# A change to a kernel

A Trainium2 kernel in Tile. Each change is traced through the code before it is run; then its result is given, and at the end why.

## The inputs

From the reference program:

~~~python
D_MODEL = 2048
BATCH = 1
SEQ = 512
DEPTH = 1
CHUNK = 64
Q_BLOCK = 2 * CHUNK
MIX_WIDTH = D_MODEL
ATTN_WIDTH = MIX_WIDTH // 2
ATTN_HEADS = 8
ATTN_HEAD_DIM = ATTN_WIDTH // ATTN_HEADS
LRU_WIDTH = MIX_WIDTH - ATTN_WIDTH
LRU_BLOCKS = 8
LRU_BLOCK_DIM = LRU_WIDTH // LRU_BLOCKS
CONV_WIDTH = 4
LRU_C = 8.0
OFF_Q = 0
OFF_K = OFF_Q + ATTN_WIDTH
OFF_V = OFF_K + ATTN_WIDTH
OFF_F = OFF_V + ATTN_WIDTH
OFF_LX = OFF_F + ATTN_HEADS
OFF_LY = OFF_LX + LRU_WIDTH
IN_COLS = OFF_LY + LRU_WIDTH
PEER_HEADS = 8
PEER_N_KEYS = 128
PEER_N_EXPERTS = PEER_N_KEYS * PEER_N_KEYS
PEER_QUERY_DIM = 256
PEER_HALF = PEER_QUERY_DIM // 2
PEER_TOPK = 16
PEER_TOKEN_BLOCK = 128
N_ADA = 6
EPS = 1e-6
kernel_name = 'hymba_fox_rglru_peer_adaln'
_drawn_inputs = setup_inputs
def setup_inputs(seed: int = 0) -> dict:
    key = jax.random.key(seed)
    ks = jax.random.split(key, 26)
    f32 = jnp.float32
    L, D = DEPTH, D_MODEL
    def nrm(k, shape, scale):
        return jax.random.normal(k, shape, f32) * scale
    a0 = jax.random.uniform(ks[12], (L, LRU_WIDTH), f32, 0.9, 0.999) ** (1.0 / LRU_C)
    return {
        'x': nrm(ks[0], (BATCH, SEQ, D), 1.0),
        'c': nrm(ks[1], (BATCH, D), 1.0),
        'w_ada': nrm(ks[2], (L, D, N_ADA * D), 0.5 * D ** -0.5),
        'b_ada': nrm(ks[3], (L, N_ADA * D), 0.01),
        'g_mix': 1.0 + nrm(ks[4], (L, D), 0.05),
        'w_in': nrm(ks[5], (L, D, IN_COLS), D ** -0.5),
        'b_f': jax.random.uniform(ks[6], (L, ATTN_HEADS), f32, 1.0, 4.0),
        'conv_w': nrm(ks[7], (L, CONV_WIDTH, LRU_WIDTH), CONV_WIDTH ** -0.5),
        'conv_b': nrm(ks[8], (L, LRU_WIDTH), 0.01),
        'lru_w_a': nrm(ks[9], (L, LRU_BLOCKS, LRU_BLOCK_DIM, LRU_BLOCK_DIM), LRU_BLOCK_DIM ** -0.5),
        'lru_b_a': nrm(ks[10], (L, LRU_WIDTH), 0.01),
        'lru_w_x': nrm(ks[11], (L, LRU_BLOCKS, LRU_BLOCK_DIM, LRU_BLOCK_DIM), LRU_BLOCK_DIM ** -0.5),
        'lru_b_x': nrm(ks[13], (L, LRU_WIDTH), 0.01),
        'lru_lambda': jnp.log(a0) - jnp.log1p(-a0),
        'g_attn_out': 1.0 + nrm(ks[14], (L, ATTN_WIDTH), 0.05),
        'g_lru_out': 1.0 + nrm(ks[15], (L, LRU_WIDTH), 0.05),
        'w_out': nrm(ks[16], (L, MIX_WIDTH, D), MIX_WIDTH ** -0.5),
        'g_ffn': 1.0 + nrm(ks[17], (L, D), 0.05),
        'peer_w_q': nrm(ks[18], (L, D, PEER_HEADS * PEER_QUERY_DIM), D ** -0.5),
        'peer_k1': nrm(ks[19], (L, PEER_HEADS, PEER_N_KEYS, PEER_HALF), PEER_HALF ** -0.5),
        'peer_k2': nrm(ks[20], (L, PEER_HEADS, PEER_N_KEYS, PEER_HALF), PEER_HALF ** -0.5),
        'peer_u': nrm(ks[21], (L, PEER_N_EXPERTS, D), D ** -0.5),
        'peer_v': nrm(ks[22], (L, PEER_N_EXPERTS, D), 1.0),
        'g_final': 1.0 + nrm(ks[23], (D,), 0.05),
    }
def setup_inputs(seed=0):
    import zlib
    import numpy as np
    out = dict(_drawn_inputs(seed))
    spreads = {}
    factors = {'conv_b': 3.893,
     'lru_b_a': 39.652,
     'lru_b_x': 8.0,
     'g_attn_out': 2.847,
     'g_lru_out': 2.672}
    for name, (base, spread) in spreads.items():
        noise = np.random.default_rng([zlib.crc32(name.encode()), seed]).standard_normal(out[name].shape)
        drawn = base * np.exp(spread * noise) if base else spread * noise
        out[name] = __import__('jax').numpy.asarray(drawn.astype(out[name].dtype))
    for name, factor in factors.items():
        out[name] = (out[name] * factor).astype(out[name].dtype)
    return out
~~~

## The kernel

This version passes the check below. Parts that the changes do not touch are left out, as marked.

~~~python
import math
from contextlib import ExitStack
import concourse.bass as bass
import concourse.tile as tile
from concourse import mybir
from concourse._compat import with_exitstack
F32 = mybir.dt.float32
F32R = mybir.dt.float32r
BF = mybir.dt.bfloat16
I32 = mybir.dt.int32
U32 = mybir.dt.uint32
AF = mybir.ActivationFunctionType
OP = mybir.AluOpType
AX = mybir.AxisListType
PSUM = bass.MemoryType.PSUM
DRAM = bass.MemoryType.DRAM
S, D, H = 512, 2048, 8
NT = S // 128
KC = D // 128
EPS = 1e-6
NB = 128
C = 8
# ... lines 23 to 29 stand in the diff
COLS = [("b_ada", 96), ("g_mix", 16), ("g_ffn", 16), ("g_attn_out", 8), ("g_lru_out", 8),
        ("conv_w", 32), ("conv_b", 8), ("lru_b_a", 8), ("lru_b_x", 8), ("lru_lambda", 8)]
COFF = {}
NCOL = 0
for _n, _w in COLS:
    COFF[_n] = NCOL
    NCOL += _w
# ... lines 37 to 44 stand in the diff
    V, A, PE, G = nc.vector, nc.scalar, nc.tensor, nc.gpsimd
    def pool(stack, name, bufs=1, **kw):
        return stack.enter_context(tc.tile_pool(name=name, bufs=bufs, reuse_waits="tile", **kw))
    const = pool(ctx, "const")
    raw = pool(ctx, "raw", 4)
    hl = pool(ctx, "hl", 3)
    dram = ctx.enter_context(tc.tile_pool(name="dram", bufs=1, space=DRAM))
    cols = const.tile([128, NCOL], F32, name="cols")
    nc.scalar.dma_start(cols, a["cols"])
    def col(n, i):
        return cols[:, COFF[n] + i:COFF[n] + i + 1]
    jp = const.tile([128, 128], I32, name="jp")
    G.iota(jp, pattern=[[1, 128]], base=0, channel_multiplier=-1)
    ident = const.tile([128, 128], F32, name="ident")
    V.tensor_scalar(ident, jp, 0.0, None, op0=OP.is_equal)
    identb = const.tile([128, 128], BF, name="identb")
    V.tensor_scalar(identb, jp, 0.0, None, op0=OP.is_equal)
    maskb = const.tile([128, 128], BF, name="maskb")
    V.tensor_scalar(maskb, jp, 0.0, -1e30, op0=OP.is_gt, op1=OP.mult)
    iota = const.tile([128, 128], F32, name="iota")
    G.iota(iota, pattern=[[1, 128]], base=0, channel_multiplier=0, allow_small_or_imprecise_dtypes=True)
    eps = const.tile([128, 1], F32, name="eps")
    V.memset(eps, EPS)
    ones = const.tile([128, 128], F32, name="ones")
    V.memset(ones, 1.0)
    def hilo(hi, lo, src):
        A.copy(hi, src)
        V.tensor_tensor(out=lo, in0=src, in1=hi, op=OP.subtract)
    def stream(src, n=1024):
        r = raw.tile([128, 1024], F32, name="raw")
        nc.sync.dma_start(r[:, :n], src)
        hi = hl.tile([128, 1024], F32R, name="shi")
        lo = hl.tile([128, 1024], F32R, name="slo")
        hilo(hi[:, :n], lo[:, :n], r[:, :n])
        return hi, lo
    def three(ah, al, bh, bl):
        return ((ah, bh), (ah, bl), (al, bh))
    def rstd(pool, ss, n, scale):
        v = pool.tile([128, 16], F32, name="rs", tag="rs", bufs=4)[:, :n]
        A.activation(v, ss, AF.Sqrt, bias=eps, scale=scale)
        V.reciprocal(v, v)
        return v
    mod = const.tile([128, 6, 16], F32, name="mod")
    b_ada = cols[:, COFF["b_ada"]:COFF["b_ada"] + 96].rearrange("p (s k) -> p s k", s=6)
    gsc = {0: const.tile([128, 16], F32, name="gs1"), 3: const.tile([128, 16], F32, name="gs2")}
    acc = const.tile([128, 6, 16, 2], F32, name="acc")
# ... lines 91 to 96 stand in the diff
    def htile():
        return ([hp.tile([128, S], F32R, name="hh", tag=f"hh{k}") for k in range(KC)],
# ... lines 99 to 111 stand in the diff
                                   op0=OP.mult, op1=OP.mult, accum_out=acc[:, s, k, half:half + 1])
        V.scalar_tensor_tensor(out=mod[:, s, k:k + 1], in0=acc[:, s, k, 0:1], scalar=acc[:, s, k, 1:2],
                               in1=b_ada[:, s, k:k + 1], op0=OP.add, op1=OP.add)
        if s in (1, 4):
            g = col("g_mix" if s == 1 else "g_ffn", k)
            V.scalar_tensor_tensor(out=gsc[s - 1][:, k:k + 1], in0=mod[:, s, k:k + 1], scalar=1.0, in1=g,
                                   op0=OP.add, op1=OP.mult)
    late_ada = [(s, k) for s in (2, 4, 3, 5) for k in range(16)]
    def some_ada(n):
# ... lines 121 to 130 stand in the diff
    nc.scalar.dma_start(wfr, a["w_f"])
# ... lines 132 to 140 stand in the diff
            xt = pro.tile([128, D], F32, name="xt", bufs=2)
            for half in range(2):
                nc.scalar.dma_start(xt[:, half * 1024:half * 1024 + 1024], a["x"][ts, half * 1024:half * 1024 + 1024])
            junk = pro.tile([128, D], BF, name="junk")
            ss = pro.tile([128, 1], F32, name="ss", bufs=4)
            A.activation(junk, xt, AF.Square, accum_out=ss)
# ... lines 147 to 158 stand in the diff
            ada(1, k)
            ada(0, k)
            A.activation(xT[:, k], xT[:, k], AF.Identity, bias=mod[:, 0, k:k + 1], scale=gsc[0][:, k:k + 1])
            A.copy(hh[k], xT[:, k])
            V.tensor_tensor(out=hlo[k], in0=xT[:, k], in1=hh[k], op=OP.subtract)
            wh, wl = stream(a["w_pro"][k], PRO * 128)
            for i, (l, r) in enumerate(three(wfh, wfl, hh[k], hlo[k])):
                PE.matmul(pf[:8], l[:, k * 8:k * 8 + 8], r, start=(k == 0 and i == 0), stop=(k == KC - 1 and i == 2))
            for j in range(PRO):
# ... lines 168 to 176 stand in the diff
    def whilo(src):
        hi, lo = wt(F32R), wt(F32R)
        hilo(hi, lo, src)
        return hi, lo
    def log1p_exp(y, p, n):
        mx = wt()[:p, :n]
        V.tensor_scalar(mx, y, 0.0, None, op0=OP.max)
        e = wt()[:p, :n]
        V.scalar_tensor_tensor(out=e, in0=mx, scalar=-2.0, in1=y, op0=OP.mult, op1=OP.add)
        A.activation(e, e, AF.Exp)
        d = wt()[:p, :n]
        V.tensor_scalar(d, e, 2.0, None, op0=OP.add)
        V.reciprocal(d, d)
        V.tensor_tensor(out=e, in0=e, in1=d, op=OP.mult)
        V.tensor_tensor(out=d, in0=e, in1=e, op=OP.mult)
        q = wt()[:p, :n]
        V.tensor_scalar(q, d, 1.0 / 15, None, op0=OP.mult)
        for k in (13, 11, 9, 7, 5, 3):
            V.scalar_tensor_tensor(out=q, in0=q, scalar=1.0 / k, in1=d, op0=OP.add, op1=OP.mult)
# ... lines 196 to 203 stand in the diff
            early[j] = wt()
# ... lines 205 to 216 stand in the diff
    sel = mc.tile([8, 8], F32R, name="sel")
    V.tensor_copy(sel, ident[:8, :8])
    nlam = wt()[:, :8]
    V.tensor_scalar(nlam, cols[:, COFF["lru_lambda"]:COFF["lru_lambda"] + 8], -1.0, None, op0=OP.mult)
    spl = log1p_exp(nlam, 128, 8)
    lp = mc.tile([128, 2, 8], F32, name="lp")
# ... lines 223 to 229 stand in the diff
            for k8 in range(8):
                k = half * 8 + k8
                for i, (l, r) in enumerate(three(wh, wl, hh[k], hlo[k])):
                    PE.matmul(p, l[:, k8 * 128:k8 * 128 + 128], r, start=(k == 0 and i == 0),
                              stop=(k == KC - 1 and i == 2))
        return p
    scale = 128 ** -0.5
    sq = {}
    def square_sum(g, t):
        s = wt()
        A.activation(s, t, AF.Square)
        if g in sq:
            V.tensor_tensor(out=sq[g], in0=sq[g], in1=s, op=OP.add)
        else:
            sq[g] = mc.tile([128, 512], F32, name=f"sq{g}")
            V.tensor_copy(sq[g], s)
    mg = {}
    def head_kq(h):
        if 3 * h < PRO:
            return early[3 * h], early[3 * h + 1]
        k = whilo(proj(3 * h))
        some_ada(1)
        q = whilo(proj(3 * h + 1))
        some_ada(1)
        return k, q
    def head_v(h):
        if 3 * h < PRO:
            return early[3 * h + 2]
        vT = wt()
# ... lines 259 to 261 left out
    def softmax(h, kq):
        (kh, kl), (qh, ql) = kq
        P = []
# ... lines 265 to 268 left out
        for i in (3, 2, 1, 0):
            L = (i + 1) * 128
            sl = slice(i * 128, L)
# ... lines 272 to 278 left out
            st = wk.tile([128, 4], F32, name="st", tag="st", bufs=8)
# ... lines 280 to 287 left out
    def attend(h, P, vT):
# ... lines 289 to 291 left out
        vh, vl = whilo(p)
        po = bank()
        pieces = []
        for grp in ((0,), (1, 3), (2,)):
# ... lines 296 to 298 left out
            for k in grp:
                for i in range(k, NT):
                    PE.transpose(pt[:, off + (i - k) * 128:off + (i - k) * 128 + 128],
                                 P[i][:, k * 128:k * 128 + 128], ident)
                here.append((k, off))
                off += (NT - k) * 128
            ph, pl = wt(F32R), wt(F32R)
            hilo(ph[:, :off], pl[:, :off], pt[:, :off])
            pieces += [(k, o, ph, pl) for k, o in here]
        for m, (k, o, ph, pl) in enumerate(pieces):
            c0 = k * 128
            for n, (l, r) in enumerate(three(vh, vl, ph, pl)):
                PE.matmul(po[:, c0:], l[:, c0:c0 + 128], r[:, o:o + S - c0], start=(m == 0 and n == 0),
                          stop=(m == NT - 1 and n == 2))
        mg[h] = mp.tile([128, S], F32, name="mg", tag="m")
        A.copy(mg[h], po)
        square_sum(0, mg[h])
    prev = None
    for h in range(H):
        kq = head_kq(h)
        if prev is not None:
            attend(*prev)
        P = softmax(h, kq)
        prev = (h, P, head_v(h))
    def lru_a(b):
        gr = wk.tile([128, 256], F32, name="gr", tag="gr", bufs=1)
# ... lines 325 to 331 stand in the diff
        for j in (2, 1, 0):
            s = 3 - j
            V.scalar_tensor_tensor(out=xc[:, s:], in0=lx[:, :S - s], scalar=cw[j], in1=xc[:, s:],
                                   op0=OP.mult, op1=OP.add)
        some_ada(1)
        return xc, whilo(xc), gw
    def lru_gate(b, xc, xhl, gw):
        gp = []
        for g in range(2):
            p = bank()
            for n, (l, r) in enumerate(three(gw[:, g * 128:g * 128 + 128], gw[:, 256 + g * 128:384 + g * 128], *xhl)):
                PE.matmul(p, l, r, start=(n == 0), stop=(n == 2))
            gp.append(p)
        r_, i_ = wt(), wt()
        A.activation(r_, gp[0], AF.Sigmoid, bias=col("lru_b_a", b))
        A.activation(i_, gp[1], AF.Sigmoid, bias=col("lru_b_x", b))
        V.tensor_tensor(out=i_, in0=i_, in1=xc, op=OP.mult)
        th = wt()
        A.activation(th, r_, AF.Tanh, scale=lp[:, 0, b:b + 1])
        A.activation(r_, r_, AF.Exp, scale=lp[:, 1, b:b + 1])
        a2 = wt()
        A.activation(a2, r_, AF.Square)
        V.scalar_tensor_tensor(out=th, in0=a2, scalar=1.0, in1=th, op0=OP.add, op1=OP.mult)
        A.activation(th, th, AF.Sqrt)
        V.tensor_tensor(out=th, in0=th, in1=i_, op=OP.mult)
        hs = wt()
        V.tensor_tensor_scan(hs, r_, th, 0.0, op0=OP.mult, op1=OP.add)
        return hs
    def lru_out(b, hs, ly):
        ge = wt()
        A.activation(ge, ly, AF.Gelu_apprx_tanh)
# ... lines 363 to 390 stand in the diff
            for k in range(4):
                PE.transpose(p[:, k * 128:k * 128 + 128],
                             mod[:, s, q * 4 + k:q * 4 + k + 1].to_broadcast([128, 128]), ident)
            A.copy(tiles[q], p)
        return tiles
    some_ada(max(0, len(late_ada) - 16))
    ga1 = row_bcast([wt() for _ in range(4)], 2, bank)
# ... lines 398 to 404 stand in the diff
                k = k2 * 2 + j
                sl = slice(j * 512, j * 512 + 512)
                for t in range(NT):
                    ts = slice(t * 128, t * 128 + 128)
                    for i, (l, r) in enumerate(((mh[k], wh), (mh[k], wl), (ml[k], wh))):
                        PE.matmul(po[t], l[:, ts], r[:, sl], start=(k == 0 and i == 0), stop=(k == KC - 1 and i == 2))
            if q < 3:
                some_ada(1)
        for t in range(NT):
            xr = wt()
            nc.sync.dma_start(xr, a["x"][t * 128:t * 128 + 128, q * 512:q * 512 + 512])
            m = mp.tile([128, 512], F32, name="x1", tag="m")
            x1[t, q] = m
            V.tensor_tensor(out=m, in0=po[t], in1=ga1[q], op=OP.mult)
            V.tensor_tensor(out=m, in0=m, in1=xr, op=OP.add)
            nc.sync.dma_start(xspill[t, q], m)
            A.activation(xr, m, AF.Square, accum_out=ssq[:, t, q:q + 1])
    s4 = const.tile([128, NT], F32, name="s4")
# ... lines 423 to 439 stand in the diff
            for t in range(NT):
                w = wk2.tile([128, 512], F32, name="w2", tag="w2")
                V.tensor_scalar(w, x1[t, q], r4[:, t:t + 1], None, op0=OP.mult)
                xs.append(w)
            pr = bank()
            for k4 in range(4):
                k = q * 4 + k4
                p = bank()
                for t in range(NT):
# ... lines 449 to 461 stand in the diff
        s2 = pool.tile([128, n], F32, name=nm, bufs=2)
        V.match_replace(s2, vals[:, 0:8], src, -3e38)
        V.max(vals[:, 8:16], s2)
        V.max_index(idx[:, 8:16], vals[:, 8:16], s2)
    def topk_tiles(pool, n):
        return (pool.tile([128, 2, H, 16], F32, name="v12", bufs=n), pool.tile([128, 2, H, 16], U32, name="i12", bufs=n),
                pool.tile([128, H, 16], F32, name="vs", bufs=n), pool.tile([128, H, 16], U32, name="ic", bufs=n))
    def topk(pool, tt, h, s1, s2):
        v12, i12, vs, ic = tt
        top16(pool, v12[:, 0, h], i12[:, 0, h], s1, 128, "mr")
        top16(pool, v12[:, 1, h], i12[:, 1, h], s2, 128, "mr")
        cd = pool.tile([128, 16, 16], F32, name="cd", bufs=2)
        V.tensor_tensor(out=cd, in0=v12[:, 0, h, :, None].to_broadcast([128, 16, 16]),
                        in1=v12[:, 1, h, None, :].to_broadcast([128, 16, 16]), op=OP.add)
        top16(pool, vs[:, h], ic[:, h], cd.rearrange("p a b -> p (a b)"), 256, "mr2")
    io16 = iota[:, None, :16]
    def decode(pool, tt):
# ... lines 479 to 488 left out
        for half in range(2):
            eq = pool.tile([128, H * 16, 16], F32, name="eq")
            V.tensor_tensor(out=eq, in0=abf[:, half, :, None].to_broadcast([128, H * 16, 16]),
                            in1=io16.to_broadcast([128, H * 16, 16]), op=OP.is_equal)
            eq4 = eq.rearrange("p (h k) m -> p h k m", h=H)
            V.tensor_tensor(out=eq4, in0=eq4, in1=idf[:, half, :, None, :].to_broadcast([128, H, 16, 16]), op=OP.mult)
            V.tensor_reduce(se[:, half], eq4, axis=AX.X, op=OP.add)
        wv = pool.tile([128, H, 16], F32, name="wv")
        V.tensor_tensor(out=wv, in0=vs, in1=vs[:, :, 0:1].to_broadcast([128, H, 16]), op=OP.subtract)
        A.activation(wv, wv, AF.Exp)
        sm = pool.tile([128, H], F32, name="sm")
        V.tensor_reduce(sm, wv, axis=AX.X, op=OP.add)
        V.reciprocal(sm, sm)
        V.tensor_tensor(out=wv, in0=wv, in1=sm[:, :, None].to_broadcast([128, H, 16]), op=OP.mult)
        return se, wv
    tk = ExitStack()
    tp = pool(tk, "tp")
    tts = [topk_tiles(tp, ND) for t in range(ND)]
    for h in range(H):
        kr = tp.tile([128, 256], F32, name="kr", bufs=2)
        nc.sync.dma_start(kr, a["k12"][h])
        kh = tp.tile([128, 256], F32R, name="kh", bufs=2)
        kl = tp.tile([128, 256], F32R, name="kl", bufs=2)
# ... lines 512 to 527 stand in the diff
            p = bank()
            c0 = half * 128
            for t in range(NT):
                ts = slice(t * 128, t * 128 + 128)
                for i, (l, r) in enumerate(three(qh, ql, kh, kl)):
                    PE.matmul(p[:, ts], l[:, ts], r[:, c0:c0 + 128], start=(i == 0), stop=(i == 2))
            s = tp.tile([128, S], F32, name=f"sc{half}", bufs=2)
            A.copy(s, p)
            nc.sync.dma_start(sspill[:, half, h], s[:, :128])
            sc.append(s)
# ... lines 538 to 547 stand in the diff
                k = half * 8 + k8
                for i, (l, r) in enumerate(three(uh, ul, dh[k], dl[k])):
                    PE.matmul(p[:, :NDT], l[:, k8 * 128:k8 * 128 + 128], r, start=(k == 0 and i == 0),
                              stop=(k == KC - 1 and i == 2))
        ge = gelu_pool.tile([128, NDT], F32, name="ge")
        A.activation(ge, p[:, :NDT], AF.Gelu_apprx_tanh)
# ... lines 554 to 560 stand in the diff
        o = otp.tile([128, 3, 128], F32, name="oT", bufs=ND)
        for i, src in enumerate((se[:, 0], se[:, 1], wv)):
# ... lines 563 to 578 stand in the diff
                V.tensor_tensor(out=o1, in0=iota[:, None, :].to_broadcast([128, 4, 128]),
                                in1=oT[t][:, 0, t0:t0 + 4, None].to_broadcast([128, 4, 128]), op=OP.is_equal)
                for j in range(4):
                    tt = t0 + j
                    o2 = dz.tile([128, 128], F32, name="o2", bufs=6)
                    V.tensor_scalar(o2, iota, oT[t][:, 1, tt:tt + 1], oT[t][:, 2, tt:tt + 1], op0=OP.is_equal, op1=OP.mult)
# ... lines 585 to 603 stand in the diff
            nc.sync.dma_start(ge, gspill[b])
        else:
# ... lines 606 to 612 stand in the diff
        gh = gp.tile([128, NDT], F32R, name="gh")
        gl = gp.tile([128, NDT], F32R, name="gl")
# ... lines 615 to 621 stand in the diff
                gh, gl = GG[c * C + b2 * 2 + j]
                sl = slice(j * 512, j * 512 + 512)
                for t in range(ND):
                    ts = slice(t * 128, t * 128 + 128)
                    for i, (l, r) in enumerate(((gh, vh), (gh, vl), (gl, vh))):
                        PE.matmul(ys[t], l[:, ts], r[:, sl], start=(b2 == 0 and j == 0 and i == 0),
                                  stop=(b2 == C // 2 - 1 and j == 1 and i == 2))
                side.send(None)
        for t in range(ND):
            dst = y[:, t, q * 512:q * 512 + 512]
            if c == 0:
                V.tensor_copy(dst, ys[t])
# ... lines 634 to 639 stand in the diff
        with tc.tile_pool(name="tp0", bufs=1, reuse_waits="tile") as tp0:
            tt = topk_tiles(tp0, 1)
            yield
            for h in range(H):
                s12 = tp0.tile([128, 2, 128], F32, name="s12", bufs=2)
                nc.sync.dma_start(s12, sspill[:, :, h])
                topk(tp0, tt, h, s12[:, 0], s12[:, 1])
                yield
                yield
            se, wv = decode(tp0, tt)
            V.tensor_copy(ew, wv.rearrange("p h k -> p (h k)"))
            V.scalar_tensor_tensor(out=ei, in0=se[:, 0].rearrange("p h k -> p (h k)"), scalar=128.0,
# ... lines 652 to 657 stand in the diff
            r = gb.tile([128, D], F32, name="gr")
            G.indirect_dma_start(out=r, out_offset=None, in_=src,
                                 in_offset=bass.IndirectOffsetOnAxis(ap=ei[:, j:j + 1], axis=0))
            return r
        n = H * 16 // SG
        for g in range(n + 1):
            for s in range(SG):
                if g < n:
                    j = g * SG + s
                    r = fetch(a["u_rows"], j)
                    V.scalar_tensor_tensor(out=r, in0=r, scalar=1.0, in1=hrow, op0=OP.mult, op1=OP.mult,
                                           accum_out=dots[:, j:j + 1])
                    yield
                if g > 0:
                    j = (g - 1) * SG + s
                    r = fetch(a["v_rows"], j)
                    V.scalar_tensor_tensor(out=y0, in0=r, scalar=dots[:, j:j + 1], in1=y0, op0=OP.mult, op1=OP.add)
                    yield
            if g < n:
                sl = slice(g * SG, g * SG + SG)
                A.activation(dots[:, sl], dots[:, sl], AF.Gelu_apprx_tanh)
                V.tensor_tensor(out=dots[:, sl], in0=dots[:, sl], in1=ew[:, sl], op=OP.mult)
        while True:
            yield
    side0 = side_work()
    NSIDE = 1 + 2 * H + 1 + 2 * H * 16 + 8
    NPUMP = (NB // C - 1) * 4 * C
    class Side:
        def __init__(self):
            self.k = 0
            self.n = 0
        def send(self, _):
            self.k += 1
            while self.n * NPUMP < self.k * NSIDE:
                next(side0)
# ... lines 693 to 725 stand in the diff
    c = np.ascontiguousarray
    w_in = np.asarray(i["w_in"])[0]
    blocks = np.concatenate([w_in[:, :3072], w_in[:, 3080:]], axis=1).reshape(2, 8, 128, 40, 128)
    blocks = blocks[:, :, :, W_ORDER, :]
    pro = blocks[:, :, :, :PRO, :].reshape(16, 128, PRO * 128)
    rest = blocks[:, :, :, PRO:, :].transpose(3, 0, 2, 1, 4).reshape(40 - PRO, 2, 128, 1024)
    w_f = w_in[:, 3072:3080].reshape(16, 128, 8).transpose(1, 0, 2).reshape(128, 128)
    k12 = np.concatenate([np.asarray(i["peer_k1"])[0][:, None], np.asarray(i["peer_k2"])[0][:, None]], axis=1)
    k12 = k12.transpose(0, 3, 1, 2).reshape(8, 128, 256)
    wg = np.concatenate([np.asarray(i["lru_w_a"])[0][:, None], np.asarray(i["lru_w_x"])[0][:, None]], axis=1)
    wg = wg.transpose(0, 2, 1, 3).reshape(8, 128, 256)
    return {
        "cols": c(np.concatenate([colm(np.asarray(i[n])[0]) for n, _ in COLS], axis=1)),
# ... lines 739 to 741 left out
        "w_pro": c(pro),
        "w_in": c(rest),
        "w_f": c(w_f),
        "b_f": c(np.asarray(i["b_f"]).reshape(8, 1)),
# ... lines 746 to 750 left out
        "peer_v": c(np.asarray(i["peer_v"])[0].reshape(NB // 2, 2, 128, 4, 512).transpose(0, 3, 2, 1, 4).reshape(NB // 2, 4, 128, 1024)),
        "u_rows": c(np.asarray(i["peer_u"])[0]),
        "v_rows": c(np.asarray(i["peer_v"])[0]),
# ... lines 754 to 767 left out
~~~

## The check

Each version is built for the chip and then run in the instruction-level simulator with its race detector on. The run must end, and the outputs must be finite and agree with the reference within bounds. A version can fail by a data race, a semaphore race, a deadlock, NaN or inf, wrong values, a read of memory that it has not written, or a refusal by the build. The simulator fills memory that was never written with NaN and refuses most reads of bytes that still belong to an earlier tile. Tile gives a tile its slot at its first write; tiles of one tag take their slots in the order in which the code first writes them, while other ready work may be reordered; a deadlock over slots is found when the kernel is built.

## Change 1, to the kernel above

~~~diff
--- before.py
+++ after.py
@@ -23,7 +23,7 @@
 PRO = 6
 ND = 3
 NDT = ND * 128
-NPRE = 20
+NPRE = 40
 GBUF = 12
 GEB = 4
 GB = 3
@@ -37,8 +37,13 @@
 W_ORDER = []
 for _h in range(8):
     W_ORDER += [8 + _h, _h, 16 + _h]
-for _b in range(8):
-    W_ORDER += [24 + _b, 32 + _b]
+W_LRU = [24]
+for _b in range(1, 8):
+    W_LRU += [24 + _b, 32 + _b - 1]
+W_LRU.append(39)
+LX_AT = [W_LRU.index(24 + _b) for _b in range(8)]
+LY_AT = [W_LRU.index(32 + _b) for _b in range(8)]
+W_ORDER += W_LRU
 @with_exitstack
 def program(ctx: ExitStack, tc: tile.TileContext, a):
     nc = tc.nc
@@ -91,6 +96,7 @@
     wstage = dram.tile([ND, NB, 128, 128], F32, name="wd")
     xspill = dram.tile([NT, 4, 128, 512], F32, name="xspill")
     gspill = dram.tile([NPRE, 128, NDT], F32, name="gspill")
+    hspill = dram.tile([128, D], F32, name="hspill")
     sspill = dram.tile([128, 2, H, 128], F32, name="sspill")
     hps = ExitStack()
     hp = pool(hps, "hp", side="right")
@@ -99,13 +105,13 @@
                 [hp.tile([128, S], F32R, name="hlo", tag=f"hl{k}") for k in range(KC)])
     mix = ExitStack()
     silp = pool(mix, "silp")
-    araw = pool(mix, "araw", 3)
     sil = silp.tile([128, D], F32, name="sil")
     nc.scalar.dma_start(sil, bass.AP(tensor=a["c"].tensor, offset=a["c"].offset, ap=[[0, 128], [1, D]]))
     A.activation(sil, sil, AF.Silu)
+    araw, pro_pool = [None], [None]
     def ada(s, k):
         for half in range(2):
-            r = araw.tile([128, 1024], F32, name="araw")
+            r = araw[0].tile([128, 1024], F32, name="araw", bufs=7 if araw[0] is pro_pool[0] else None)
             n0 = (s * 16 + k) * 128
             nc.sync.dma_start(r, a["w_ada"][n0:n0 + 128, half * 1024:half * 1024 + 1024])
             V.scalar_tensor_tensor(out=r, in0=r, scalar=1.0, in1=sil[:, half * 1024:half * 1024 + 1024],
@@ -121,10 +127,11 @@
         for _ in range(n):
             if late_ada:
                 ada(*late_ada.pop(0))
-    pss = ExitStack()
-    ps = pool(pss, "ps", 8, space=PSUM)
+    ps = pool(ctx, "ps", 6, space=PSUM)
     def bank():
         return ps.tile([128, 512], F32, name="ps", tag="ps")
+    def pbank():
+        return ps.tile([128, 512], F32, name="pj", tag="pj", bufs=2)
     hh, hlo = htile()
     pacc = {}
     wfr = const.tile([128, 128], F32, name="wfr")
@@ -132,9 +139,10 @@
     wfh = const.tile([128, 128], F32R, name="wfh")
     wfl = const.tile([128, 128], F32R, name="wfl")
     hilo(wfh, wfl, wfr)
-    bf_col = const.tile([8, 1], F32, name="bf")
-    nc.scalar.dma_start(bf_col, a["b_f"])
+    bf_row = const.tile([128, 8], F32, name="bf")
+    nc.scalar.dma_start(bf_row, bass.AP(tensor=a["b_f"].tensor, offset=a["b_f"].offset, ap=[[0, 128], [1, 8]]))
     with tc.tile_pool(name="pro", bufs=1, reuse_waits="tile") as pro:
+        araw[0] = pro_pool[0] = pro
         xT = pro.tile([128, KC, S], F32, name="xT")
         for t in range(NT):
             ts = slice(t * 128, t * 128 + 128)
@@ -147,12 +155,12 @@
             r = rstd(pro, ss, 1, 1.0 / D)
             A.activation(xt, xt, AF.Copy, scale=r)
             for k4 in range(4):
-                p = bank()
+                p = pbank()
                 for k in range(4):
                     kk = k4 * 4 + k
                     PE.transpose(p[:, k * 128:k * 128 + 128], xt[:, kk * 128:kk * 128 + 128], ident)
                 A.copy(xT[:, k4 * 4:k4 * 4 + 4, ts], p.rearrange("p (k t) -> p k t", k=4))
-        pf = bank()
+        pf = pbank()
         for j in range(PRO):
             pacc[j] = bank()
         for k in range(KC):
@@ -168,9 +176,10 @@
                 for i, (l, r) in enumerate(three(wh, wl, hh[k], hlo[k])):
                     PE.matmul(pacc[j], l[:, j * 128:j * 128 + 128], r, start=(k == 0 and i == 0),
                               stop=(k == KC - 1 and i == 2))
+    araw[0] = pool(mix, "araw", 3)
     mp = pool(mix, "mp", 16)
     work = ExitStack()
-    wk = pool(work, "wk", 18)
+    wk = pool(work, "wk", 17)
     mc = pool(work, "mc")
     def wt(dt=F32):
         return wk.tile([128, 512], dt, name="w" if dt == F32 else "wr", tag="w")
@@ -196,8 +205,6 @@
         V.scalar_tensor_tensor(out=q, in0=q, scalar=1.0, in1=e, op0=OP.add, op1=OP.mult)
         V.scalar_tensor_tensor(out=q, in0=q, scalar=2.0, in1=mx, op0=OP.mult, op1=OP.add)
         return q
-    ny = wt()[:8]
-    V.tensor_scalar(ny, pf[:8], bf_col, -1.0, op0=OP.add, op1=OP.mult)
     early = {}
     for j in range(PRO):
         if j % 3 == 2:
@@ -205,12 +212,21 @@
             A.copy(early[j], pacc[j])
         else:
             early[j] = whilo(pacc[j])
-    sp = log1p_exp(ny, 8, 512)
+    fs = wt()[:8]
+    A.copy(fs, pf[:8])
+    p = pbank()
+    for t in range(NT):
+        PE.transpose(p[:, t * 8:t * 8 + 8], fs[:, t * 128:t * 128 + 128], ident[:8, :8])
+    ny = wt()[:, :32]
+    V.scalar_tensor_tensor(out=ny.rearrange("p (t h) -> p t h", t=NT), in0=p[:, :32].rearrange("p (t h) -> p t h", t=NT),
+                           scalar=-1.0, in1=bf_row[:, None, :].to_broadcast([128, NT, 8]), op0=OP.mult, op1=OP.subtract)
+    sp = log1p_exp(ny, 128, 32)
     V.tensor_scalar(sp, sp, math.sqrt(128.0), None, op0=OP.mult)
+    p = pbank()
+    for t in range(NT):
+        PE.transpose(p[:8, t * 128:t * 128 + 128], sp[:, t * 8:t * 8 + 8], ident)
     cum = wt()[:8]
-    one8 = wt()[:8]
-    V.memset(one8, 1.0)
-    V.tensor_tensor_scan(cum, one8, sp, 0.0, op0=OP.mult, op1=OP.add)
+    V.tensor_tensor_scan(cum, ones[:8, :1].to_broadcast([8, 512]), p[:8], 0.0, op0=OP.mult, op1=OP.add)
     cumh = mc.tile([8, 512], F32R, name="cumh")
     cuml = mc.tile([8, 512], F32R, name="cuml")
     hilo(cumh, cuml, cum)
@@ -223,7 +239,7 @@
     V.tensor_scalar(lp[:, 0], spl, 8.0, None, op0=OP.mult)
     V.tensor_scalar(lp[:, 1], spl, -8.0, None, op0=OP.mult)
     def proj(j):
-        p = bank()
+        p = pbank()
         b = j - PRO
         for half in range(2):
             wh, wl = stream(a["w_in"][b, half])
@@ -325,7 +341,7 @@
         nc.sync.dma_start(gr, a["w_gate"][b])
         gw = wt(F32R)
         hilo(gw[:, :256], gw[:, 256:], gr)
-        lx = proj(24 + 2 * b)
+        lx = proj(24 + LX_AT[b])
         xc = wt()
         cw = [col("conv_w", j * 8 + b) for j in range(4)]
         V.tensor_scalar(xc, lx, cw[3], col("conv_b", b), op0=OP.mult, op1=OP.add)
@@ -363,28 +379,40 @@
         mg[8 + b] = mp.tile([128, S], F32, name="mg", tag="m")
         V.tensor_tensor(out=mg[8 + b], in0=hs, in1=ge, op=OP.mult)
         square_sum(1, mg[8 + b])
+    def normalize(g, nm):
+        p = bank()
+        for t in range(NT):
+            PE.matmul(p[:, t:t + 1], sq[g][:, t * 128:t * 128 + 128], ones[:, :1], start=True, stop=True)
+        r = rstd(wk, p[:, :NT], NT, 1.0 / 1024)
+        p = bank()
+        for t in range(NT):
+            PE.transpose(p[:, t * 128:t * 128 + 128], r[:, t:t + 1].to_broadcast([128, 128]), ident)
+        rb = wt()
+        A.copy(rb, p)
+        for b in range(8):
+            k = g * 8 + b
+            V.scalar_tensor_tensor(out=mg[k], in0=mg[k], scalar=col(nm, b), in1=rb, op0=OP.mult, op1=OP.mult)
+    hs = {}
+    def lru_y(b):
+        ly = proj(24 + LY_AT[b])
+        some_ada(1)
+        lru_out(b, hs[b], ly)
     for b in range(8):
         x = lru_a(b)
         if prev is not None:
             attend(*prev)
             prev = None
-        hs = lru_gate(b, *x)
-        ly = proj(25 + 2 * b)
-        some_ada(1)
-        lru_out(b, hs, ly)
+            normalize(0, "g_attn_out")
+        hs[b] = lru_gate(b, *x)
+        if b > 0:
+            lru_y(b - 1)
+    lru_y(7)
     mh, ml = htile()
-    def normalize(g, nm):
-        p = bank()
-        PE.matmul(p, ones, sq[g], start=True, stop=True)
-        r = wt()
-        A.activation(r, p, AF.Sqrt, bias=eps, scale=1.0 / 1024)
-        V.reciprocal(r, r)
-        for b in range(8):
-            k = g * 8 + b
-            V.scalar_tensor_tensor(out=mg[k], in0=mg[k], scalar=col(nm, b), in1=r, op0=OP.mult, op1=OP.mult)
-            hilo(mh[k], ml[k], mg[k])
-    normalize(0, "g_attn_out")
+    for k in range(8):
+        hilo(mh[k], ml[k], mg[k])
     normalize(1, "g_lru_out")
+    for k in range(8, 16):
+        hilo(mh[k], ml[k], mg[k])
     def row_bcast(tiles, s, bank):
         for q in range(4):
             p = bank()
@@ -398,7 +426,7 @@
     x1 = {}
     ssq = const.tile([128, NT, 4], F32, name="ssq")
     for q in range(4):
-        po = [bank() for _ in range(NT)]
+        po = [bank(), bank(), bank(), pbank()]
         for k2 in range(KC // 2):
             wh, wl = stream(a["w_out"][q, k2])
             for j in range(2):
@@ -423,17 +451,7 @@
     V.tensor_reduce(s4, ssq, axis=AX.X, op=OP.add)
     r4 = rstd(const, s4, NT, 1.0 / D)
     work.close()
-    hps.close()
-    ffn = ExitStack()
-    h2p = pool(ffn, "h2p", side="right")
-    late = pool(ffn, "late", side="right")
-    h2gs = ExitStack()
-    h2gp = pool(h2gs, "h2gp", side="right")
-    dh = [h2p.tile([128, NDT], F32R, name="dh", tag=f"dh{k}") for k in range(KC)]
-    dl = [h2p.tile([128, NDT], F32R, name="dl", tag=f"dl{k}") for k in range(KC)]
-    gh2 = [h2gp.tile([128, 128], F32R, name="gh2", tag=f"gh{k}") for k in range(KC)]
-    gl2 = [h2gp.tile([128, 128], F32R, name="gl2", tag=f"gl{k}") for k in range(KC)]
-    hrow = late.tile([128, D], F32, name="hrow")
+    wh2, wl2 = htile()
     with tc.tile_pool(name="wk2", bufs=12, reuse_waits="tile") as wk2:
         for q in range(4):
             xs = []
@@ -449,13 +467,17 @@
                     PE.transpose(p[:, t * 128:t * 128 + 128], xs[t][:, k4 * 128:k4 * 128 + 128], ident)
                 f = wk2.tile([128, 512], F32, name="w2", tag="w2")
                 A.activation(f, p, AF.Identity, bias=mod[:, 3, k:k + 1], scale=gsc[3][:, k:k + 1])
-                V.tensor_copy(dh[k], f[:, 128:])
-                V.tensor_tensor(out=dl[k], in0=f[:, 128:], in1=dh[k], op=OP.subtract)
-                A.copy(gh2[k], f[:, :128])
-                V.tensor_tensor(out=gl2[k], in0=f[:, :128], in1=gh2[k], op=OP.subtract)
+                V.tensor_copy(wh2[k], f)
+                V.tensor_tensor(out=wl2[k], in0=f, in1=wh2[k], op=OP.subtract)
                 PE.transpose(pr[:, k4 * 128:k4 * 128 + 128], f[:, :128], ident)
-            A.copy(hrow[:, q * 512:q * 512 + 512], pr)
+            hr = wk2.tile([128, 512], F32, name="w2", tag="w2")
+            A.copy(hr, pr)
+            nc.sync.dma_start(hspill[:, q * 512:q * 512 + 512], hr)
     mix.close()
+    ffn = ExitStack()
+    h2p = pool(ffn, "h2p")
+    dh = [h2p.tile([128, NDT], F32R, name="dh", tag=f"dh{k}") for k in range(KC)]
+    dl = [h2p.tile([128, NDT], F32R, name="dl", tag=f"dl{k}") for k in range(KC)]
     def top16(pool, vals, idx, src, n, nm):
         V.max(vals[:, 0:8], src)
         V.max_index(idx[:, 0:8], vals[:, 0:8], src)
@@ -512,16 +534,14 @@
         hilo(kh, kl, kr)
         sc = []
         for half in range(2):
-            p = bank()
+            p = pbank()
             for hv in range(2):
                 wh, wl = stream(a["w_q"][h * 2 + half, hv])
                 for k8 in range(8):
                     k = hv * 8 + k8
-                    ws = slice(k8 * 128, k8 * 128 + 128)
-                    for i, (l, r, r2) in enumerate(((wh, dh[k], gh2[k]), (wh, dl[k], gl2[k]), (wl, dh[k], gh2[k]))):
-                        st, sp_ = k == 0 and i == 0, k == KC - 1 and i == 2
-                        PE.matmul(p[:, 128:], l[:, ws], r, start=st, stop=sp_)
-                        PE.matmul(p[:, :128], l[:, ws], r2, start=False, stop=sp_, skip_group_check=True)
+                    for i, (l, r) in enumerate(three(wh, wl, wh2[k], wl2[k])):
+                        PE.matmul(p, l[:, k8 * 128:k8 * 128 + 128], r, start=(k == 0 and i == 0),
+                                  stop=(k == KC - 1 and i == 2))
             qh = tp.tile([128, S], F32R, name="qh", bufs=2)
             ql = tp.tile([128, S], F32R, name="ql", bufs=2)
             hilo(qh, ql, p)
@@ -538,10 +558,13 @@
         for t in range(ND):
             ts = slice((t + 1) * 128, (t + 2) * 128)
             topk(tp, tts[t], h, sc[0][:, ts], sc[1][:, ts])
-    h2gs.close()
+        for k in range(2 * h, 2 * h + 2):
+            A.copy(dh[k], wh2[k][:, 128:])
+            A.copy(dl[k], wl2[k][:, 128:])
+    hps.close()
     GG = {}
-    def ustage(b, bank, gelu_pool):
-        p = bank()
+    def ustage(b, gelu_pool):
+        p = pbank()
         for half in range(2):
             uh, ul = stream(a["peer_u"][b, half])
             for k8 in range(8):
@@ -554,7 +577,14 @@
         return ge
     ots = ExitStack()
     otp = pool(ots, "otp", side="right")
+    gq = pool(ots, "gq", 2, side="right")
     oT = []
+    pre = [0]
+    def ahead(frac):
+        while pre[0] < min(NPRE, NPRE * frac):
+            ge = ustage(pre[0], gq)
+            nc.sync.dma_start(gspill[pre[0]], ge)
+            pre[0] += 1
     for t in range(ND):
         se, wv = decode(tp, tts[t])
         p = bank()
@@ -563,16 +593,13 @@
             PE.transpose(p[:, i * 128:i * 128 + 128], src.rearrange("p h k -> p (h k)"), ident)
         A.copy(o, p[:, :384].rearrange("p (i t) -> p i t", i=3))
         oT.append(o)
+        ahead((t + 1) * 0.07)
     tk.close()
-    pre = 0
-    with tc.tile_pool(name="dz", bufs=1, reuse_waits="tile") as dz, tc.tile_pool(name="gq", bufs=2, reuse_waits="tile") as gq:
+    with tc.tile_pool(name="dz", bufs=1, reuse_waits="tile") as dz:
         for t in range(ND):
             ws = dz.tile([128, NB, 128], F32, name="ws")
             for t4 in range(32):
-                if (t * 32 + t4) * NPRE >= pre * 32 * ND and pre < NPRE:
-                    ge = ustage(pre, bank, gq)
-                    nc.sync.dma_start(gspill[pre], ge)
-                    pre += 1
+                ahead(0.21 + 0.65 * (t * 32 + t4) / (32 * ND))
                 p = bank()
                 o1 = dz.tile([128, 4, 128], F32, name="o1", bufs=2)
                 t0 = t4 * 4
@@ -585,19 +612,15 @@
                     PE.matmul(p[:, j * 128:j * 128 + 128], o2, o1[:, j], start=True, stop=True)
                 A.copy(ws[:, :, t0:t0 + 4].rearrange("p i t -> p t i"), p.rearrange("p (t i) -> p t i", t=4))
             nc.sync.dma_start(wstage[t].rearrange("i p t -> p i t"), ws)
+        ahead(1)
     ots.close()
-    pss.close()
     dn = ExitStack()
     yp = pool(dn, "yp")
     gp = pool(dn, "gp", GBUF)
     wp = pool(dn, "wp", 2)
-    pA = pool(dn, "pA", 2, space=PSUM)
-    pY = pool(dn, "pY", 6, space=PSUM)
     y = yp.tile([128, ND, D], F32, name="y")
     y0 = yp.tile([128, D], F32, name="y0")
     V.memset(y0, 0.0)
-    def pa_bank():
-        return pA.tile([128, 512], F32, name="pa")
     def gtile(b):
         if b < NPRE:
             ge = wp.tile([128, NDT], F32, name="ge", bufs=GEB)
@@ -606,7 +629,7 @@
             class P:
                 def tile(self, *a_, **k_):
                     return wp.tile(*a_, bufs=GEB, **k_)
-            ge = ustage(b, pa_bank, P())
+            ge = ustage(b, P())
         w = wp.tile([128, ND, 128], F32, name="w")
         nc.sync.dma_start(w, wstage[:, b].rearrange("t p c -> p t c"))
         V.tensor_tensor(out=ge, in0=ge, in1=w.rearrange("p t c -> p (t c)"), op=OP.mult)
@@ -615,7 +638,7 @@
         hilo(gh, gl, ge)
         GG[b] = (gh, gl)
     def vstage(c, q):
-        ys = [pY.tile([128, 512], F32, name="py") for _ in range(ND)]
+        ys = [bank() for _ in range(ND)]
         for b2 in range(C // 2):
             vh, vl = stream(a["peer_v"][c * C // 2 + b2, q])
             for j in range(2):
@@ -634,6 +657,7 @@
             else:
                 V.tensor_tensor(out=dst, in0=dst, in1=ys[t], op=OP.add)
     sides = ExitStack()
+    late = pool(sides, "late")
     def side_work():
         ew = late.tile([128, H * 16], F32, name="ew")
         ei = late.tile([128, H * 16], I32, name="ei")
@@ -652,6 +676,8 @@
                                    in1=se[:, 1].rearrange("p h k -> p (h k)"), op0=OP.mult, op1=OP.add)
             yield
         gb = pool(sides, "gb", GB)
+        hrow = late.tile([128, D], F32, name="hrow")
+        nc.sync.dma_start(hrow, hspill)
         dots = late.tile([128, H * 16], F32, name="dots")
         SG = 8
         def fetch(src, j):
@@ -693,33 +719,80 @@
                 self.n += 1
     side = Side()
     NCH = NB // C
+    ssf = const.tile([128, NT, 4], F32, name="ssf")
     for b in range(C):
         gtile(b)
-    for c in range(NCH):
+    for c in range(NCH - 1):
         for q in range(4):
-            if c + 1 < NCH:
-                for b in range((c + 1) * C + q * C // 4, (c + 1) * C + (q + 1) * C // 4):
-                    gtile(b)
+            for b in range((c + 1) * C + q * C // 4, (c + 1) * C + (q + 1) * C // 4):
+                gtile(b)
             vstage(c, q)
+    while side.n < NSIDE:
+        side.n += 1
+        next(side0)
     sides.close()
-    ffn.close()
-    fin = pool(dn, "fin", side="right")
-    ga2 = row_bcast([fin.tile([128, 512], F32, name="ga", bufs=4) for _ in range(4)], 5, pa_bank)
+    fin = pool(dn, "fin")
+    ga2 = row_bcast([fin.tile([128, 512], F32, name="ga", bufs=4) for _ in range(4)], 5, pbank)
     gf = fin.tile([128, D], F32, name="gf")
     nc.scalar.dma_start(gf, bass.AP(tensor=a["g_final"].tensor, offset=a["g_final"].offset, ap=[[0, 128], [1, D]]))
-    for t in range(NT):
-        yt = y0 if t == 0 else y[:, t - 1, :]
-        xr = fin.tile([128, D], F32, name="xr", bufs=2)
-        for q in range(4):
-            nc.scalar.dma_start(xr[:, q * 512:q * 512 + 512], xspill[t, q])
-            V.tensor_tensor(out=yt[:, q * 512:q * 512 + 512], in0=yt[:, q * 512:q * 512 + 512], in1=ga2[q], op=OP.mult)
-        V.tensor_tensor(out=yt, in0=yt, in1=xr, op=OP.add)
-        ss = fin.tile([128, 1], F32, name="fss", bufs=2)
-        A.activation(xr, yt, AF.Square, accum_out=ss)
+    def pre_out(t, q, yq):
+        xr = fin.tile([128, 512], F32, name="xr", bufs=4)
+        nc.sync.dma_start(xr, xspill[t, q])
+        V.tensor_tensor(out=yq, in0=yq, in1=ga2[q], op=OP.mult)
+        V.tensor_tensor(out=yq, in0=yq, in1=xr, op=OP.add)
+        return xr
+    def post_out(t, q, yq, junk):
+        A.activation(junk, yq, AF.Square, accum_out=ssf[:, t, q:q + 1])
+        V.tensor_tensor(out=yq, in0=yq, in1=gf[:, q * 512:q * 512 + 512], op=OP.mult)
+    def write_out(t, yt):
+        ss = fin.tile([128, 1], F32, name="fss", bufs=4)
+        V.tensor_reduce(ss, ssf[:, t], axis=AX.X, op=OP.add)
         r = rstd(fin, ss, 1, 1.0 / D)
-        V.scalar_tensor_tensor(out=yt, in0=yt, scalar=r, in1=gf, op0=OP.mult, op1=OP.mult)
-        nc.sync.dma_start(a["out"][0, t * 128:t * 128 + 128, :], yt)
+        for half in range(2):
+            hs_ = slice(half * 1024, half * 1024 + 1024)
+            if half:
+                A.activation(yt[:, hs_], yt[:, hs_], AF.Copy, scale=r)
+            else:
+                V.tensor_scalar(yt[:, hs_], yt[:, hs_], r, None, op0=OP.mult)
+            nc.sync.dma_start(a["out"][0, t * 128:t * 128 + 128, hs_], yt[:, hs_])
+    c = NCH - 1
+    for q in range(4):
+        qs = slice(q * 512, q * 512 + 512)
+        jk = [pre_out(t + 1, q, y[:, t, qs]) for t in range(ND)]
+        ys = [bank() for _ in range(ND)]
+        tiles = [(c * C + b2 * 2 + j, b2, j) for b2 in range(C // 2) for j in range(2)]
+        vv = {}
+        def mm(t, b, b2, j):
+            if b2 not in vv:
+                vv[b2] = stream(a["peer_v"][c * C // 2 + b2, q])
+            vh, vl = vv[b2]
+            gh, gl = GG[b]
+            sl = slice(j * 512, j * 512 + 512)
+            ts = slice(t * 128, t * 128 + 128)
+            for i, (l, r) in enumerate(((gh, vh), (gh, vl), (gl, vh))):
+                PE.matmul(ys[t], l[:, ts], r[:, sl], start=(b2 == 0 and j == 0 and i == 0),
+                          stop=(b2 == C // 2 - 1 and j == 1 and i == 2))
+        cut = 4 if q == 3 else 8
+        for u in tiles[:cut]:
+            for t in range(ND):
+                mm(t, *u)
+        for t in range(ND):
+            for u in tiles[cut:]:
+                mm(t, *u)
+        for t in range(ND):
+            yq = y[:, t, qs]
+            xr = jk[t]
+            V.tensor_tensor(out=xr, in0=ys[t], in1=ga2[q], op=OP.mult)
+            V.tensor_tensor(out=yq, in0=yq, in1=xr, op=OP.add)
+            post_out(t + 1, q, yq, xr)
+            if q == 3:
+                write_out(t + 1, y[:, t, :])
+        yq = y0[:, qs]
+        post_out(0, q, yq, pre_out(0, q, yq))
+        if q == 3:
+            write_out(0, y0)
     dn.close()
+    ffn.close()
 def layouts(i, np):
     def colm(v):
         return np.asarray(v).reshape(-1, 128).T
~~~

### Trace

1. Hunks in order.
- NPRE 20→40, which sizes `gspill`. W_ORDER's LRU part is reordered, with `LX_AT`/`LY_AT`.
- New DRAM tile `hspill`. `araw` moves into `pro` (7 buffers), then to `mix` (3).
- PSUM: one pool in `ctx`, tag "ps" 6 banks and tag "pj" 2.
- `bf_row` [128,8] replaces `bf_col`. `wk` goes from 18 to 17. The forget gate runs token-major.
- `proj` uses `pbank`. `normalize` is rewritten and runs earlier. `lru_y` lags by one block.
- `po` takes three "ps" banks and one "pj". h2 goes into `wh2/wl2` in `hp`, `hrow` goes through `hspill`, and `dh/dl` are copied later.
- `ahead` schedules `ustage`. Downstream PSUM pools are dropped, `late` moves, and the last chunk and output are rewritten.

2. Does W_LRU match the calls? The list is 24, 25, 32, 26, 33, … 31, 38, 39: 1+14+1 = 16 entries. LX_AT is 0, 1, 3, …, 13; LY_AT is 2, 4, …, 14, 15. `proj(24 + LX_AT[b])` subtracts PRO and reads `w_in[b, half]`, and `layouts` permutes by the same W_ORDER. For b=7, lx is entry 13 (value 31) and ly is entry 15 (value 39). Every index selects its own block.

3. PSUM count: 6+2 = 8 banks. In the prologue `pf` holds one "pj" and `pacc` holds all six "ps"; transposes rotate "pj" before that. Afterwards `A.copy(fs, pf[:8])` frees `pf`. The first new `pbank()` takes the other slot and the second takes `pf`'s. In w_out, three "ps" and one "pj" are held per q, so a second set of four fits. `vstage` takes three of six and `ustage` one of two. No group holds what it awaits.

4. Forget gate. `fs` [8,512] is transposed in four [8,128] pieces to p[:, t*8:+8]. `ny` = p·(−1) − bf_row, which equals the old (pf+b)·(−1). `bf_row` comes from a DMA with step 0 over 128 partitions and 8 contiguous values, so every partition holds all heads. `log1p_exp(ny, 128, 32)` slices `wt()` to match. The transpose back writes p[:8, t*128:+128], four blocks covering 512. The scan takes `ones[:8, :1]` broadcast in SBUF and one PSUM input; the Trainium skill's PSUM page allows VectorE at most one PSUM tensor input, which is met. All bytes read are written first.

5. Do 17 "w" slots suffice? `early` holds 2+2+1+2+2+1 = 10. Then fs, ny, mx, e, d, q, cum make 17, with fs already releasable. At b=0, `attend` meets x (gw, xc, two halves) 4 + P 4 (if P uses this tag; its lines are left out) + vT 1 + vh, vl 2 = 11. vT frees, then the pieces add 2, 2, 2 while P[0], P[1], then P[2] and P[3] free after their transposes. The peak stays near 14. `hs[b]` waits across four tiles of `lru_a`, five of `lru_gate` and `ge`: eleven live. No cycle forms.

6. `normalize`. The matmul with sq as stationary and `ones[:, :1]` moving gives a [128,1] token sum per t. Four single `start=True` matmuls share a bank; could a later one damage an earlier? `first_mm` clears bits, not data, and none accumulates again, so the four columns stand. `r` is [128,4]; transposing its broadcast columns yields rb[m, t*128+n] = r[n,t]. `normalize(0)` follows `attend(*prev)` for head 7, so sq[0] is complete. `hilo(mh[k]...)` follows each normalization, and `htile()` is called after `lru_y(7)`, so its slot waits on the last `hh` read.

7. h2. `wh2, wl2 = htile()` reuses slots after the w_out matmuls. `f` is [128,512], and w_q now runs one 512-column group, within one bank. Each head copies `dh[2h..2h+1]` from columns 128 on; eight heads cover 16. `hps.close()` follows, and the first `ustage` follows that. `hspill` is written per q, four 512-column pieces, before `hrow` loads it; the row order matches the old `A.copy(hrow...)`.

8. SBUF in the attention phase: `wk` loses 2048, "rs" adds 256, const 64. It shrinks from a passing state. Prologue: const about 6.5 KiB + 40 + hp 64 + sil 8 + xT 32 + xt 16 + junk 4 + araw 28, about 199 KiB. It fits the roughly 208.

9. The top-k phase now holds hp and h2p together; is there room? const 6688 + raw 16384 + hl 24576 + hp 65536 + h2p 49152 = 162336, leaving about 50,500 of about 212,800. tp: topk tiles 9216, kr/kh/kl 6144, qh/ql 8192, scores 8192, mr 1024, cd 2048, mr2 2048, eq 8192, wv 512, sm 32, se 1024 = 46624. `abf` and `idf` at 1024 each give 48672, leaving about 1,800. Further decode tiles are in left-out lines, so this margin cannot be fully closed; one more [128,2,128] tile still fits with about 800 bytes left.

10. Downstream: 47648 (const, raw, hl) + h2p 49152 + yp 32768 + gp 36864 + wp 9216 + late 9728 + gb 24576 = 209952; spare about 2,900. The total is the old one plus the const growth, since `late` only changes side. `fin`, about 24.5 KiB, opens after `late` and `gb` close. Stack order: left h2p, dn, sides, fin; `dn.close()` precedes `ffn.close()`. Right: hp closes before `otp`, `gq` open.

11. `ahead`: t=0 gives 2.8, so three blocks; then 6, 9; the loop reaches about 34, and `ahead(1)` finishes 40. All of `gspill` is written before `gtile` reads it. `gq` closes afterwards with `ots`.

12. Side work: 15·4·8 = 480 sends equals NPUMP, so n reaches 282. Yields needed: 1+16+1+256 = 274. `y0` is complete before `sides.close()`.

13. Last chunk. `pre_out` forms y·ga2 + x1; then xr = ys·ga2 is added, the full residual. Three `xr` plus one for row block 0 match four buffers. At q=3, cut 4 keeps b2=2 and 3 streams live across t: two of three hl slots. start falls on b2=0, j=0, i=0 and stop on b2=3, j=1, i=2 for each t. `ssf[:, t, q]` is written for all four q before `write_out`; `gf` before the scale by r commutes. Tile orders these accesses.

14. Weighing: every value path traced closes. The riskiest new occupancy is `tp` beside hp and h2p, about 49 KiB against about 50,500 bytes, leaving only a residue in the unseen decode lines. The riskiest new access is `hrow` through `hspill`, closed by the per-q DMA of `hr` that covers all 2048 columns. A pass is forecast, with a space refusal the main alternative.

Verdict before the run: it passes the check (chance of passing: 82 in 100).

### Result

The version passed the check.

## Why change 1 passed

A near version deadlocked:

~~~text
DeadlockException: Deadlock detected!
Tile gr_3383 (needed by I-3384, InstDMACopy from kernel.py::341) is waiting for a slot of tag 'gr' (without tag= or offset=, a tile's tag is its name) of pool 'wk' (bufs=1); all of that tag's slots are held by gr_3202.
Tile ps_1025 (needed by I-1026, InstMatmult from kernel.py::212) is waiting for a slot of tag 'ps' (without tag= or offset=, a tile's tag is its name) of pool 'ps' (bufs=6); all of that tag's slots are held by ps_284, ps_285, ps_286, ps_287, ps_288, ps_289.
[cut]
~~~

From that version to this one:

~~~diff
--- before.py
+++ after.py
@@ -206,7 +206,14 @@
         V.scalar_tensor_tensor(out=q, in0=q, scalar=2.0, in1=mx, op0=OP.mult, op1=OP.add)
         return q
+    early = {}
+    for j in range(PRO):
+        if j % 3 == 2:
+            early[j] = wt()
+            A.copy(early[j], pacc[j])
+        else:
+            early[j] = whilo(pacc[j])
     fs = wt()[:8]
     A.copy(fs, pf[:8])
-    p = bank()
+    p = pbank()
     for t in range(NT):
         PE.transpose(p[:, t * 8:t * 8 + 8], fs[:, t * 128:t * 128 + 128], ident[:8, :8])
@@ -216,5 +223,5 @@
     sp = log1p_exp(ny, 128, 32)
     V.tensor_scalar(sp, sp, math.sqrt(128.0), None, op0=OP.mult)
-    p = bank()
+    p = pbank()
     for t in range(NT):
         PE.transpose(p[:8, t * 128:t * 128 + 128], sp[:, t * 8:t * 8 + 8], ident)
@@ -226,11 +233,4 @@
     sel = mc.tile([8, 8], F32R, name="sel")
     V.tensor_copy(sel, ident[:8, :8])
-    early = {}
-    for j in range(PRO):
-        if j % 3 == 2:
-            early[j] = wt()
-            A.copy(early[j], pacc[j])
-        else:
-            early[j] = whilo(pacc[j])
     nlam = wt()[:, :8]
     V.tensor_scalar(nlam, cols[:, COFF["lru_lambda"]:COFF["lru_lambda"] + 8], -1.0, None, op0=OP.mult)
~~~

The riskiest place is the token-major forget gate, which needs a PSUM bank for its transposes while `pacc` holds all six "ps" banks. The passing version writes `p = pbank()` there, so the transposes use tag "pj" (two banks, of which `pf` holds one until `A.copy(fs, pf[:8])`). The `early` copies, which release `pacc`, come before the gate.

The near version had `p = bank()` and the `early` loop after the gate. The message says `ps_1025`, needed by a matmul instruction, waits while `ps_284` to `ps_289` hold all six slots. Those six are the `pacc` tiles. Their readers, the `early` copies, write `wt()` tiles of tag "w". Tiles of one tag are first written in code order, so these queue behind `ny`, which needs `p`. `p` waits for `pacc` and `pacc` waits for `early`. That is the cycle, found at build, so no program exists.

The `gr_3383` wait is likely a consequence: its slot is held by `gr_3202`, whose readers are stuck later in the same "w" order.

The deciding rule is Tile's slot order, as stated in the check, together with the message. Either edit alone (banks or order) likely breaks the cycle; not run.

On a chip. No chip run of this version is shown, and a pass in the simulator leaves that open.

The trace in hindsight. The forecast was right. Step 3 decided it: it gave `pf` one "pj" bank, `pacc` six "ps" banks, and the gate's transposes the free "pj" slot. It did not mention that the `early` copies also precede the gate, which puts their tiles ahead of `ny` in the tag-"w" order.

One small count is off. Step 11: "the loop reaches about 34". At the last trip the bound is 40 × 0.8532 = 34.13, and `while` runs on at 34, so `pre[0]` ends at 35. `ahead(1)` still brings it to 40.

Steps 5 (tag of `P`) and 9 (decode tiles) rested partly on left-out lines. The pass settles both for this build: space and slots sufficed.

To carry over. When work that needs a PSUM slot is added near tiles that fill that tag, check that the reader releasing them can run first, including that its own output tile is not queued, by first-write order of its tag, behind a tile needing the new slot.
